# Two-layer transformer forward: FFN, attention, convolutions, cross-attention and PEER experts

A Trainium2 kernel in Tile, and a series of changes to it. Each change is traced through the code, then its result is given.

The kernel keeps the residual stream feature-major in `xT` and streams the projection weights through `raw` tiles, which `Weights.split` turns into F32R high and low halves on ScalarE and VectorE, except for the pieces named in `whole`. `mm3` sums three products of those halves in a PSUM bank, and `proj_fm` hands its banks to an evacuation function such as `cf_evac` or `gate_evac`. Generators in `background` (the `ada` modulations, `conv_cf`, `topk`) are advanced by `step` and `tick`, so that their VectorE work is traced in between the projections' own instructions. Tiles of one tag share `bufs` slots, and a tile's slot is freed when all of its accessors are done. The framework derives data order from tile accesses, while `issue_after` and `keep_in_program_order` only add issue order.

## The inputs

The reference program's inputs, by name, type and shape:

~~~text
x: float32 [1, 256, 1024]
c: float32 [1, 1024]
ada_w: float32 [2, 1024, 9216]
ada_b: float32 [2, 9216]
norm_g: float32 [2, 3, 1024]
ffn_w_in: float32 [2, 2, 1024, 5632]
ffn_w_out: float32 [2, 2, 2816, 1024]
a_w_qkv: float32 [1, 1024, 3072]
a_w_o: float32 [1, 1024, 1024]
a_lambda: float32 [1, 4, 64]
a_subln_g: float32 [1, 128]
rel_bias: float32 [32, 8]
kv_ada_w: float32 [1024, 2048]
kv_ada_b: float32 [2048]
kv_norm_g: float32 [1024]
kv_w: float32 [1024, 2048]
fgate_w: float32 [1024, 16]
fgate_b: float32 [16]
b_w_q: float32 [1, 1024, 1024]
b_w_o: float32 [1, 1024, 1024]
final_g: float32 [1024]
mem_2: float32 [1, 256, 1024]
norm_mix_g_2: float32 [1, 1024]
w_in_2: float32 [1, 1024, 7168]
cf_b_pw1_2: float32 [1, 2048]
sc_conv_w_2: float32 [1, 3, 1024]
sc_w_out_2: float32 [1, 1024, 1024]
cf_conv_w_2: float32 [1, 31, 1024]
cf_conv_b_2: float32 [1, 1024]
cf_ln_g_2: float32 [1, 1024]
cf_ln_b_2: float32 [1, 1024]
cf_w_pw2_2: float32 [1, 1024, 1024]
cf_b_pw2_2: float32 [1, 1024]
w_mix_out_2: float32 [1, 1024, 1024]
norm_xa_g_2: float32 [1, 1024]
norm_mem_g_2: float32 [1, 1024]
w_q_2: float32 [1, 1024, 1024]
w_kv_2: float32 [1, 1024, 2048]
w_xo_2: float32 [1, 1024, 1024]
norm_peer_g_2: float32 [1, 1024]
w_peer_q_2: float32 [1, 1024, 2048]
peer_subkeys_2: float32 [1, 2, 128, 128]
peer_u_2: float32 [1, 16384, 1024]
peer_v_2: float32 [1, 16384, 1024]
final_norm_g_2: float32 [1024]
~~~

## The kernel

This version passes the check below. Parts that the changes do not touch are left out, as marked.

~~~python
import math
from contextlib import ExitStack, nullcontext
import numpy as np
import concourse.bass as bass
import concourse.tile as tile
from concourse import mybir
from concourse._compat import with_exitstack
F32 = mybir.dt.float32
F32R = mybir.dt.float32r
BF16 = mybir.dt.bfloat16
U32 = mybir.dt.uint32
AF = mybir.ActivationFunctionType
ALU = mybir.AluOpType
PSUM = bass.MemoryType.PSUM
D = 1024
T = 256
KT = 8
FH = 2816
FKT = FH // 128
TE = T + 2
EPS = 1e-6
BIG = 1e30
NEG = -3.0e38
NB = 32
LAM0 = 0.8 - 0.6 * math.exp(-0.3 * 0)
VEC = {}
# ... lines 27 to 35 left out
NVEC = _n
def t5_bucket(rel):
    n = np.maximum(rel, 0)
    me = NB // 2
    nf = np.maximum(n, 1).astype(np.float32)
    large = me + (np.log(nf / me) / math.log(128 / me) * (NB - me)).astype(np.int32)
    return np.where(n < me, n, np.minimum(large, NB - 1))
@with_exitstack
def forward(ctx: ExitStack, tc: tile.TileContext, io, out, tap=None):
    nc = tc.nc
    pe, act, dve, pool, sync = nc.tensor, nc.scalar, nc.vector, nc.gpsimd, nc.sync
    const = ctx.enter_context(tc.tile_pool(name="const", bufs=1))
    xp = ctx.enter_context(tc.tile_pool(name="xp", bufs=1))
    hp = ctx.enter_context(tc.tile_pool(name="hp", bufs=1))
    ps = ctx.enter_context(tc.tile_pool(name="ps", bufs=4, space=PSUM))
    wkp = [None]
    BANKS = {"mm": 3, "lg": 2, "pt": 1, "po": 2}
    def bank(tag, shape):
        return ps.tile(shape, F32, tag=tag, name=tag, bufs=BANKS[tag])
    def mm_bank(shape):
        return bank("mm", shape)
    def work(tag, shape, dt=F32, bufs=2, pool_=None):
        return (pool_ or wkp[0]).tile(shape, dt, tag=tag, name=tag, bufs=bufs)
    cst = const.tile([128, 4, 128], F32, name="cst")
    vec = const.tile([128, NVEC], F32, name="vec")
    xT = xp.tile([128, KT, T], F32, name="xT")
    ones0 = const.tile([128, 256], F32, name="ones0")
    ones = ones0[:, 0:128]
    eps_c = const.tile([128, 1], F32, name="eps_c")
# ... lines 65 to 68 left out
    def v(name, i=0, n=1):
        c = VEC[name][0] + i
        return vec[:, c:c + n]
    class Weights:
        def __init__(self, pool_, raw_bufs, bufs):
            self.p, self.rb, self.b = pool_, raw_bufs, bufs
            self.raw = None
        def pieces(self, src, n=2048, whole=(), loads=1):
            raw = self.p.tile([128, 2048], F32, tag="raw", name="raw", bufs=self.rb)
            for i in range(loads):
                c = slice(i * n // loads, (i + 1) * n // loads)
                last_load[0] = sync.dma_start(out=raw[:, c], in_=src[:, c])
            o = 0
            while o < n:
                m = min(1024, n - o)
                yield (raw[:, o:o + m],) if o // 1024 in whole else self.split(raw[:, o:o + m], m)
                o += m
        def split(self, r, m):
            hi = self.p.tile([128, 1024], F32R, tag="whi", name="whi", bufs=self.b)
            lo = self.p.tile([128, 1024], F32R, tag="wlo", name="wlo", bufs=self.b)
            act.activation(hi[:, :m], r, AF.Copy)
            last_split[0] = dve.tensor_tensor(lo[:, :m], r, hi[:, :m], op=ALU.subtract)
            return hi, lo
    background = []
    gate = [None]
    last_load = [None]
    last_split = [None]
    paced = [False]
    rate = [1.0, 0.0]
    def after(ref):
        return tc.issue_after(ref[0].ins) if ref[0] is not None else nullcontext()
    def step(n=1):
        for _ in range(n):
            while background:
                try:
                    with after(last_split) if paced[0] else nullcontext():
                        next(background[0])
                    break
                except StopIteration:
                    background.pop(0)
    def tick():
        rate[1] += rate[0]
        while rate[1] >= 1.0:
            rate[1] -= 1.0
            step()
    def mm3(o, a, b, start, stop):
        pe.matmul(o, a[0], b[0], start=start, stop=False)
        pe.matmul(o, a[0], b[1], start=False, stop=False)
        pe.matmul(o, a[1], b[0], start=False, stop=stop)
    def tok(h, k, a=0, b=T):
        return h[0][:, k, a:b], h[1][:, k, a:b]
    def blk(piece, k, n=128):
        return piece[0][:, k * n:(k + 1) * n], piece[1][:, k * n:(k + 1) * n]
    def split_into(pair_hi, pair_lo, src, func=AF.Copy, **kw):
        act.activation(pair_hi, src, func, **kw)
        dve.tensor_tensor(pair_lo, src, pair_hi, op=ALU.subtract)
    class Stat:
        def __init__(self, on_pe=False):
            self.ps = bank("po", [128, 2, 128])
            self.acc = None
            self.k = 0
            self.on_pe = on_pe
        def sum(self, sq, first, last_):
            for t in range(2):
                o, b = (self.ps, ones0) if first and t == 0 else (self.ps[:, t, :], ones)
                pe.matmul(o, sq[:, t * 128:(t + 1) * 128], b, start=first and t == 0,
                          stop=last_ and t == 1, skip_group_check=True)
        def add(self, ap, scale=1.0):
            sq = work("sq", [128, T], bufs=3)
            act.activation(sq, ap, AF.Square, scale=scale)
            self.k += 1
            if self.on_pe:
                self.sum(sq, self.k == 1, self.k == KT)
            elif self.k == KT:
                self.sum(self.acc, True, False)
                self.sum(sq, False, True)
            elif self.acc is None:
                self.acc = sq
            else:
                acc = work("sqa", [128, T], bufs=3)
                pool.tensor_tensor(acc, self.acc, sq, op=ALU.add)
                self.acc = acc
        def rstd(self):
            r = work("rstd", [128, 2], bufs=3)
            act.activation(r, self.ps[:, :, 0], AF.Sqrt, scale=1.0 / D, bias=eps_c)
            dve.reciprocal(r, r)
            return r
        def rstd_after(self, r1):
            r = work("rstd", [128, 2], bufs=3)
            dve.tensor_tensor(r, r1, r1, op=ALU.mult)
            dve.tensor_tensor(r, self.ps[:, :, 0], r, op=ALU.mult)
            act.activation(r, r, AF.Sqrt, scale=1.0 / D, bias=eps_c)
            dve.reciprocal(r, r)
            return r
    def along_row(r):
        o = bank("pt", [128, T])
        for t in range(2):
            pe.matmul(o[:, t * 128:(t + 1) * 128], r[:, t:t + 1].to_broadcast([128, 128]), ident,
                      start=True, stop=True)
        return o
    def h_tiles():
        return (hp.tile([128, KT, TE], F32R, tag="hhi", name="hi"), hp.tile([128, KT, TE], F32R, tag="hlo", name="lo"))
    class Norm:
        def __init__(self, a, b=None, h=None):
            self.a, self.b = a, b
            self.h = h_tiles() if h is None else h
            if b is not None and h is None:
                hi, lo = (t[:, :, T:TE] for t in self.h)
                bb = b.unsqueeze(2).to_broadcast([128, KT, 2])
                act.activation(hi, bb, AF.Copy)
                dve.tensor_tensor(lo, bb, hi, op=ALU.subtract)
        def add(self, k):
            hi, lo = tok(self.h, k)
            act.activation(hi, xT[:, k, :], AF.Copy, scale=self.a[:, k:k + 1])
            dve.scalar_tensor_tensor(lo, xT[:, k, :], self.a[:, k:k + 1], hi, op0=ALU.mult, op1=ALU.subtract)
        def scaled_by(self, st, r=None):
            self.row = along_row(st.rstd() if r is None else r)
            self.row_s = const.tile([128, T], F32, tag="row", name="row", bufs=1)
            act.activation(self.row_s, self.row, AF.Copy)
            return self
# ... lines 189 to 205 left out
        def scale(self, keep=None, r=None):
            row = self.row if r is None else along_row(r)
            for k in range(KT):
                hi, lo = tok(self.h, k)
                t = work("nt", [128, T], bufs=3) if keep is None else keep[:, k, :]
                dve.scalar_tensor_tensor(t, xT[:, k, :], self.a[:, k:k + 1], row, op0=ALU.mult, op1=ALU.mult)
                if self.b is None:
                    split_into(hi, lo, t)
                else:
                    act.activation(hi, t, AF.Identity, bias=self.b[:, k:k + 1])
                    gate[0] = dve.scalar_tensor_tensor(lo, t, self.b[:, k:k + 1], hi, op0=ALU.add, op1=ALU.subtract)
    def fm_pair(p0, p1, h):
        o = [mm_bank([128, T]), mm_bank([128, T])]
        for k in range(KT):
            for oo, pp in zip(o, (p0, p1)):
                mm3(oo, blk(pp, k), tok(h, k), k == 0, k == KT - 1)
        return o
    def fm_one(p, h, h32=None):
        o = mm_bank([128, T])
        for k in range(KT):
            if len(p) == 1:
                pe.matmul(o, p[0][:, k * 128:(k + 1) * 128], h32[:, k, :], start=(k == 0), stop=(k == KT - 1))
                continue
            mm3(o, blk(p, k), tok(h, k), k == 0, k == KT - 1)
        return o
    def proj_fm(W, name, h, consume, c0=0, c1=None, whole=(), h32=None, ahead=None, norm=None, wide=False):
        src = io[name]
        for c in range(c0, src.shape[0] if c1 is None else c1):
            late = (norm is not None) + (norm is not None or wide) if c == c0 else norm is not None and c == c0 + 1
            it = iter(ahead) if ahead and c == c0 else W.pieces(src[c], whole=() if late else whole)
            if norm is not None and c == c0:
                o = norm.pair(next(it), next(it), keep=h32)
            elif late:
                o = fm_pair(next(it), next(it), h)
            else:
                o = (fm_one(p, h, h32) for p in it)
            for i, oo in enumerate(o):
                consume(2 * c + i, oo)
            tick()
    def proj_tm(W, src, h, dst, scale=None):
        o = [mm_bank([128, T]), mm_bank([128, T])]
        it = W.pieces(src)
        for half in range(2):
            p = next(it)
            for kk in range(4):
                k = half * 4 + kk
                for t in range(2):
                    mm3(o[t], tok(h, k, t * 128, t * 128 + 128),
                        blk(p, kk, 256), k == 0, k == KT - 1)
        for t in range(2):
            act.activation(dst[:, t, :], o[t], AF.Copy, scale=1.0 if scale is None else scale[:, t:t + 1])
        tick()
    wsk = ExitStack()
    wp = wsk.enter_context(tc.tile_pool(name="wp", bufs=1))
    wkp[0] = wsk.enter_context(tc.tile_pool(name="wk", bufs=1))
    W = Weights(wp, 3, 4)
    xkv = wsk.enter_context(tc.tile_pool(name="xkv", bufs=1))
    xa_k = xkv.tile([128, KT, T], F32, name="xa_k")
    xa_v = xkv.tile([128, 2, D], F32, name="xa_v")
    first = ExitStack()
    adap = first.enter_context(tc.tile_pool(name="adap", bufs=1))
    msk = ExitStack()
    memp = msk.enter_context(tc.tile_pool(name="memp", bufs=1))
    act.preload_act_table(AF.Sqrt)
    memT = memp.tile([128, KT, T], F32, name="memT")
    for k in (0, 4):
        sync.dma_start(out=memT[:, k:k + 4, :], in_=io["memT"][:, k:k + 4, :])
        if k == 0:
            sync.dma_start(out=vec, in_=io["vec"])
    mods = {}
    def ada_part(src, chunk0, bias, name):
        acc = const.tile([128, KT], F32, name=f"acc_{name}")
        for c in range(4):
            raw = adap.tile([128, 2, D], F32, tag="araw", name="araw", bufs=2)
            with after(last_load):
                sync.dma_start(out=raw, in_=src[chunk0 + c])
            for i in range(2):
                with after(last_split):
                    dve.tensor_tensor_reduce(
                        out=raw[:, i, :], in0=raw[:, i, :], in1=cb, scale=1.0, scalar=0.0,
                        op0=ALU.mult, op1=ALU.add, accum_out=acc[:, 2 * c + i:2 * c + i + 1])
            if c < 3:
                yield
        m = const.tile([128, KT], F32, name=f"mod_{name}")
        dve.tensor_tensor(m, acc, bias, op=ALU.add)
        kind = name[-3:-1]
        if kind == "sc":
            g = v("kv_norm_g", 0, 8) if name[0] == "k" else v(
                "norm_g", (int(name[0]) * 3 + int(name[-1]) - 1) * 8, 8)
            dve.scalar_tensor_tensor(m, m, 1.0, g, op0=ALU.add, op1=ALU.mult)
        elif kind == "gt" and name[-1] != "2":
            dve.tensor_scalar(m, m, 0.5, None, op0=ALU.mult)
        mods[name] = m
        yield
    def ada_all():
        parts = [f"{k}{n}" for n in (1, 2, 3) for k in ("sh", "sc", "gt")]
        for layer in range(2):
            if layer == 1:
                for i, nm in enumerate(("k_sh1", "k_sc1")):
                    yield from ada_part(io["kv_ada"], 4 * i, v("kv_ada_b", 8 * i, 8), nm)
            for i, nm in enumerate(parts):
                yield from ada_part(io[f"ada{layer}"], 4 * i, v("ada_b", 72 * layer + 8 * i, 8),
                                    f"{layer}_{nm}")
    ada = ada_all()
    background.append(ada)
    def mod(name):
        while name not in mods:
            next(ada)
        return mods[name]
    gm_ = v("norm_mem_g_2", 0, 8)
    hm = [memp.tile([128, KT, T], F32R, name=n) for n in ("mhi", "mlo")]
    st = Stat(on_pe=True)
    for k in range(KT):
        st.add(memT[:, k, :])
        hi, lo = tok(hm, k)
        act.activation(hi, memT[:, k, :], AF.Copy, scale=gm_[:, k:k + 1])
        dve.scalar_tensor_tensor(lo, memT[:, k, :], gm_[:, k:k + 1], hi, op0=ALU.mult, op1=ALU.subtract)
    ahead = list(W.pieces(io["w_xk"][0], loads=2))
    sync.dma_start(out=cst, in_=io["cst"])
    cb = adap.tile([128, D], F32, name="cb")
    sync.dma_start(out=cb, in_=bass.AP(tensor=io["c"].tensor, offset=io["c"].offset, ap=[[0, 128], [1, D]]))
    rm = st.rstd()
    act.activation(cb, cb, AF.Silu)
    rm_row = memp.tile([128, T], F32, name="rm_row")
    act.activation(rm_row, along_row(rm), AF.Copy)
    def xa_k_evac(n, o):
        dve.tensor_tensor(xa_k[:, n, :], o, rm_row, op=ALU.mult)
    proj_fm(W, "w_xk", hm, xa_k_evac, wide=True, ahead=ahead)
    sync.dma_start(out=xT, in_=io["xT"])
    for c in range(4):
        proj_tm(W, io["w_xv"][c], hm, xa_v[:, :, c * 256:(c + 1) * 256], scale=rm)
    msk.close()
    rate[0] = 0.6
    st = Stat(on_pe=True)
    for k in range(KT):
        st.add(xT[:, k, :])
    def residual(n, o, s, st, norm):
        dve.scalar_tensor_tensor(xT[:, n, :], o, s, xT[:, n, :], op0=ALU.mult, op1=ALU.add)
        st.add(xT[:, n, :])
        norm.add(n)
    def ffn(f, norm, gate, following, more=None, done=False):
        with tc.tile_pool(name="ff", bufs=1) as fp:
            ghi = fp.tile([128, FKT, T], F32R, name="ghi")
            glo = fp.tile([128, FKT, T], F32R, name="glo")
            src = io[f"ffn_in{f}"]
            h = norm.h
            for j in range(FKT):
                it = W.pieces(src[j])
                if j == 0 and not done:
                    og, ou = norm.pair(next(it), next(it))
                elif j < 2:
                    og, ou = fm_pair(next(it), next(it), h)
                else:
                    og = fm_one(next(it), h)
                    ou = fm_one(next(it), h)
                sg = work("sil", [128, T], bufs=2)
                act.activation(sg, og, AF.Silu)
                pr = work("pr", [128, T], bufs=2)
                dve.tensor_tensor(pr, sg, ou, op=ALU.mult)
                split_into(ghi[:, j, :], glo[:, j, :], pr)
                tick()
            tc.keep_in_program_order(act.preload_act_table(AF.Sqrt))
            s = mod(gate)
            st = Stat()
            nxt = following()
            src = io[f"ffn_out{f}"]
            def stream():
                for c in range(src.shape[0]):
                    for p in W.pieces(src[c]):
                        for k in range(8):
                            yield blk(p, k)
                    tick()
            wb = stream()
            for n in range(KT):
                o = mm_bank([128, T])
                for k in range(FKT):
                    mm3(o, next(wb), (ghi[:, k, :], glo[:, k, :]), k == 0, k == FKT - 1)
                residual(n, o, s[:, n:n + 1], st, nxt)
                if more is not None:
                    more.add(xT[:, n, :], scale=v("final_g", n))
        return st, nxt
    def norm_of(sc, sh):
        return Norm(mod(sc), mod(sh))
    norm = norm_of("0_sc1", "0_sh1")
    norm.scale(r=st.rstd())
    st, norm = ffn(0, norm, "0_gt1", lambda: norm_of("0_sc2", "0_sh2"), done=True)
    if tap:
        tap("x_ffn0", xT)
    rate[0] = 0.4
    with tc.tile_pool(name="aa", bufs=1) as ap_:
        h = norm.scaled_by(st).h
        V = ap_.tile([128, 2, D], F32, name="V")
        TB = ap_.tile([128, 8, 256], F32, name="TB")
        olo = ap_.tile([128, 8, 256], F32R, name="olo")
        qk = {}
        qz = [ap_.tile([128, 2, 256], F32, name=f"qz{i}") for i in range(4)]
        for t in qz:
            pool.memset(t[64:128, 0, :], 0.0)
            pool.memset(t[0:64, 1, :], 0.0)
        def a_q(n, o):
            t = qz[n % 4]
            for m in range(2):
                rows = slice(m * 64, m * 64 + 64)
                act.activation(t[rows, m, :], o[rows, :], AF.Copy, scale=-0.125)
            qk["q", n] = t
        def a_k(n, o):
            t = ap_.tile([128, 256], F32, tag="kT", name="kT", bufs=4)
            act.activation(t, o, AF.Copy)
            qk["k", n] = t
        def a_head(hd, ss):
            qT, kT = qk.pop(("q", hd)), qk.pop(("k", hd))
            e = ap_.tile([128, 2, 384], F32, tag="e", name="e", bufs=2)
            nmx = ap_.tile([128, 4], F32, tag="nmx", name="nmx", bufs=2)
            s = ap_.tile([128, 4], F32, tag="sm", name="sm", bufs=2)
# ... lines 420 to 430 left out
            rs = ap_.tile([128, 4], F32, tag="rs", name="rs", bufs=2)
            dve.reciprocal(rs, s)
            dve.tensor_scalar(rs[:, 2:4], rs[:, 2:4], nlam, None, op0=ALU.mult)
            w = ap_.tile([128, 384], F32, tag="w", name="w", bufs=2)
# ... lines 435 to 441 left out
            wT = ap_.tile([128, 384], F32, tag="wT", name="wT", bufs=2)
# ... lines 443 to 448 left out
            o = ap_.tile([128, 2, 128], F32, tag="on", name="on", bufs=4)
# ... lines 450 to 463 left out
        def a_v(c):
            proj_tm(W, io["a_v"][c], h, V[:, :, c * 256:(c + 1) * 256])
        late = []
        for g in range(4):
            proj_fm(W, "a_q", h, a_q, g, g + 1, norm=norm if g == 0 else None)
            proj_fm(W, "a_k", h, a_k, g, g + 1, wide=(g == 0))
            if g == 0:
                oh = ap_.tile([32, 384], F32, tag="w", name="oh", bufs=2)
                rb = ap_.tile([32, 8], F32, name="rb")
                sync.dma_start(out=oh, in_=io["t5"])
                sync.dma_start(out=rb, in_=io["rel_bias"])
                mrow = ap_.tile([8, 384], F32, tag="wT", name="mrow", bufs=2)
# ... lines 476 to 479 left out
                gneg = ap_.tile([8, 384], F32, tag="w", name="gneg", bufs=2)
                dve.scalar_tensor_tensor(gneg, pf, -1.0, mrow, op0=ALU.mult, op1=ALU.add)
                TF = ap_.tile([128, 8, 256], F32, tag="ohi", name="TF")
# ... lines 483 to 488 left out
                lamb = ap_.tile([128, 4, 64], F32, name="lamb")
                la = io["a_lambda"]
                sync.dma_start(out=lamb, in_=bass.AP(tensor=la.tensor, offset=la.offset, ap=[[0, 128], [64, 4], [1, 64]]))
                lj = ap_.tile([128, 64], F32, name="lj")
                ls = ap_.tile([128, 2], F32, name="ls")
# ... lines 494 to 496 left out
                le = ap_.tile([128, 2], F32, name="le")
                act.activation(le, ls, AF.Exp)
                nlam = ap_.tile([128, 1], F32, name="nlam")
                dve.tensor_tensor(nlam, le[:, 1:2], le[:, 0:1], op=ALU.subtract)
                dve.tensor_scalar(nlam, nlam, -LAM0, None, op0=ALU.add)
                g08 = ap_.tile([128, 1], F32, name="g08")
# ... lines 503 to 507 left out
                ohi = ap_.tile([128, 8, 256], F32R, tag="ohi", name="ohi")
            if g < 3:
                a_v(g + 1)
            ss = ap_.tile([128, 4], F32, tag="ss", name="ss", bufs=2)
# ... lines 512 to 516 left out
            rr = ap_.tile([128, 4], F32, tag="rr", name="rr", bufs=2)
# ... lines 518 to 535 left out
    bp = bsk.enter_context(tc.tile_pool(name="bp", bufs=1))
    kA = bp.tile([128, 16, T], F32, name="kA")
    vB = bp.tile([128, 2, D], F32, name="vB")
    FN = bp.tile([16, T], F32, name="FN")
# ... lines 540 to 542 left out
    with tc.tile_pool(name="kvp", bufs=1) as kp:
        hk = norm.scaled_by(st, r).h
        fg = kp.tile([128, KT, 16], F32, name="fg")
        fgh = kp.tile([128, KT, 16], F32R, name="fgh")
        fgl = kp.tile([128, KT, 16], F32R, name="fgl")
        fb = kp.tile([16, 1], F32, name="fb")
# ... lines 549 to 551 left out
        def k_evac(n, o):
            for i in range(2):
                act.activation(kA[0:64, 2 * n + i, :], o[64 * i:64 * i + 64, :], AF.Copy)
# ... lines 555 to 558 left out
        zb = kp.tile([16, T], F32, name="zb")
        dve.tensor_scalar(zb, z, fb, None, op0=ALU.add)
        az = kp.tile([16, T], F32, name="az")
# ... lines 562 to 565 left out
        lft = kp.tile([128, 2, 16], F32, name="lft")
# ... lines 567 to 574 left out
        FT = kp.tile([16, T], F32, name="FT")
# ... lines 576 to 588 left out
    with tc.tile_pool(name="ba", bufs=1) as ap_:
        h = norm.scaled_by(st).h
        ohi = ap_.tile([128, KT, 256], F32R, name="bohi")
        olo = ap_.tile([128, KT, 256], F32R, name="bolo")
        mask = ap_.tile([128, 256], F32, name="mask")
# ... lines 594 to 596 left out
        qA = ap_.tile([128, 16, T], F32, name="qA")
# ... lines 598 to 600 left out
        def b_q(n, o):
            for i in range(2):
                act.activation(qA[0:64, 2 * n + i, :], o[64 * i:64 * i + 64, :], AF.Copy, scale=-0.125)
        def b_pair(n):
            po = bank("po", [128, 2, 2, 128])
            o = ap_.tile([128, 2, 128], F32, tag="on", name="on", bufs=2)
            cols = slice(n * 128, n * 128 + 128)
            for i in range(2):
# ... lines 609 to 612 left out
                e = ap_.tile([128, 384], F32, tag="e", name="e", bufs=3)
                nmx = ap_.tile([128, 2], F32, tag="nmx", name="nmx", bufs=3)
                s_ = ap_.tile([128, 2], F32, tag="sm", name="sm", bufs=3)
# ... lines 616 to 625 left out
                wT = ap_.tile([128, 384], F32, tag="wT", name="wT", bufs=2)
# ... lines 627 to 650 left out
    gfm = const.tile([128, KT], F32, name="gfm")
# ... lines 652 to 662 left out
    def residual2(n, o, st, norm):
        dve.tensor_tensor(xT[:, n, :], o, xT[:, n, :], op=ALU.add)
        st.add(xT[:, n, :])
        norm.add(n)
    with tc.tile_pool(name="cv", bufs=1) as cp:
        h32 = cp.tile([128, KT, T], F32, name="h32")
        h = norm.scaled_by(st, r12).h
        cf = cp.tile([128, KT, 288], F32, name="cf")
        cfc = cp.tile([128, KT, T], F32, name="cfc")
        scx = cp.tile([128, KT, 258], F32, name="scx")
        gsc = cp.tile([128, KT, T], F32, name="gsc")
        gcf = cp.tile([128, KT, T], F32, name="gcf")
        pool.memset(cf[:, :, 0:30], 0.0)
        pool.memset(scx[:, :, 0:2], 0.0)
        ready = [0]
        def conv_cf():
            for i0 in range(0, KT, 2):
                while i0 + 1 >= ready[0]:
                    yield
                for j in range(31):
                    for i in (i0, i0 + 1):
                        w, o = v("cf_conv_w_2", i * 31 + j), cfc[:, i, :]
                        if j == 0:
                            dve.tensor_scalar(o, cf[:, i, 0:T], w, v("cf_conv_b_2", i), op0=ALU.mult, op1=ALU.add)
                            continue
                        dve.scalar_tensor_tensor(o, cf[:, i, j:j + T], w, o, op0=ALU.mult, op1=ALU.add)
                        yield
        held = {}
        def cf_evac(n, o):
            i = n // 2
            if n % 2 == 0:
                held["a"] = o
                return
            sg = work("sil", [128, T], bufs=2)
            act.activation(sg, o, AF.Sigmoid, bias=v("cf_b_pw1_2", 8 + i))
            dve.scalar_tensor_tensor(cf[:, i, 30:30 + T], held["a"], v("cf_b_pw1_2", i), sg,
                                     op0=ALU.add, op1=ALU.mult)
            ready[0] = i + 1
            step(4)
        def scx_evac(n, o):
            i = n // 2
            if n % 2 == 0:
                t = work("pr", [128, T], bufs=2)
                act.activation(t, o, AF.Copy)
                held["c"] = t
                return
            dve.tensor_tensor(scx[:, i, 2:2 + T], held["c"], o, op=ALU.mult)
            step(6)
        yhi = cp.tile([128, KT, T], F32R, tag="phi", name="yhi", bufs=2)
        ylo = cp.tile([128, KT, T], F32R, tag="plo", name="ylo", bufs=2)
        def scb_evac(i, o):
            t = cp.tile([128, T], F32, tag="sct", name="sct", bufs=2)
            act.activation(t, scx[:, i, 0:T], AF.Copy, scale=v("sc_conv_w_2", i * 3))
            for j in (1, 2):
                dve.scalar_tensor_tensor(t, scx[:, i, j:j + T], v("sc_conv_w_2", i * 3 + j), t,
                                         op0=ALU.mult, op1=ALU.add)
            dve.tensor_tensor(t, t, o, op=ALU.mult)
            split_into(yhi[:, i, :], ylo[:, i, :], t)
            step(4)
        def gate_evac(n, o):
            act.activation((gsc if n < 8 else gcf)[:, n % 8, :], o, AF.Sigmoid)
            step(4)
        conv = conv_cf()
        background.append(conv)
        proj_fm(W, "w_cf", h, cf_evac, norm=norm, h32=h32)
        proj_fm(W, "w_scx", h, scx_evac, whole=(1,), h32=h32)
        proj_fm(W, "w_scb", h, scb_evac, whole=(1,), h32=h32)
        proj_fm(W, "w_gate", h, gate_evac, 0, 4, whole=(1,), h32=h32)
        proj_fm(W, "w_gate", h, gate_evac, 4, 8)
        def sc_out(n, o):
            dve.tensor_tensor(gsc[:, n, :], gsc[:, n, :], o, op=ALU.mult)
            step(4)
        for _ in conv:
            pass
        background.clear()
        pm = bank("po", [128, T])
        for i in range(KT):
            pe.matmul(pm, ones, cfc[:, i, :], start=(i == 0), stop=(i == KT - 1))
        mu = cp.tile([128, T], F32, name="mu")
        act.activation(mu, pm, AF.Copy, scale=1.0 / D)
        st = Stat(on_pe=True)
        for i in range(KT):
            dve.tensor_tensor(cfc[:, i, :], cfc[:, i, :], mu, op=ALU.subtract)
            st.add(cfc[:, i, :])
        r = along_row(st.rstd())
        chi = cp.tile([128, KT, T], F32R, tag="phi", name="chi", bufs=2)
        clo = cp.tile([128, KT, T], F32R, tag="plo", name="clo", bufs=2)
        for i in range(KT):
            t = work("nt", [128, T], bufs=3)
            dve.tensor_tensor(t, cfc[:, i, :], r, op=ALU.mult)
            act.activation(cfc[:, i, :], t, AF.Silu, scale=v("cf_ln_g_2", i), bias=v("cf_ln_b_2", i))
            split_into(chi[:, i, :], clo[:, i, :], cfc[:, i, :])
        proj_fm(W, "sc_w_out", (yhi, ylo), sc_out)
        mhi = cp.tile([128, KT, T], F32R, tag="phi", name="mhi", bufs=2)
        mlo = cp.tile([128, KT, T], F32R, tag="plo", name="mlo", bufs=2)
        row = along_row(r1)
        for k in range(KT):
            dve.scalar_tensor_tensor(xT[:, k, :], xT[:, k, :], v("final_g", k), row, op0=ALU.mult, op1=ALU.mult)
        if tap:
            tap("x_first", xT)
        def pw2(n, o):
            dve.scalar_tensor_tensor(gcf[:, n, :], o, v("cf_b_pw2_2", n), gcf[:, n, :], op0=ALU.add, op1=ALU.mult)
            dve.tensor_tensor(gcf[:, n, :], gcf[:, n, :], gsc[:, n, :], op=ALU.add)
            split_into(mhi[:, n, :], mlo[:, n, :], gcf[:, n, :])
        proj_fm(W, "cf_w_pw2", (chi, clo), pw2, wide=True)
        st = Stat()
        tc.keep_in_program_order(act.preload_act_table(AF.Sqrt))
        norm = Norm(v("norm_xa_g_2", 0, 8))
        proj_fm(W, "w_mix_out", (mhi, mlo), lambda n, o: residual2(n, o, st, norm), wide=True)
    if tap:
        tap("x_conv", xT)
    h = norm.scaled_by(st).h
    with tc.tile_pool(name="xa", bufs=1) as ap_:
        pw = ctx.enter_context(tc.tile_pool(name="pw", bufs=1, side="right"))
        ohi = ap_.tile([128, KT, 256], F32R, name="xohi")
        olo = ap_.tile([128, KT, 256], F32R, name="xolo")
        qs = {}
        def x_q(n, o):
            t = ap_.tile([128, 256], F32, tag="qT", name="qT", bufs=4)
            act.activation(t, o, AF.Copy, scale=1.0 / 16)
            qs[n] = t
        def x_head(hd):
# ... lines 785 to 789 left out
            nmx = ap_.tile([128, 2], F32, tag="nmx", name="nmx", bufs=2)
            dve.tensor_reduce(nmx, lg, axis=mybir.AxisListType.X, op=ALU.max, negate=True)
            e = ap_.tile([128, 2, T], F32, tag="e", name="e", bufs=2)
            s_ = ap_.tile([128, 2], F32, tag="sm", name="sm", bufs=2)
# ... lines 794 to 802 left out
            wT = ap_.tile([128, 2, T], F32, tag="wT", name="wT", bufs=2)
            act.activation(wT, pt, AF.Copy)
            po = bank("po", [128, 2, T])
            for d in range(2):
                c = hd * 256 + d * 128
                for m in range(2):
                    pe.matmul(po[:, d, :], xa_v[:, m, c:c + 128], wT[:, m, :], start=(m == 0), stop=(m == 1))
            act.activation(ohi[:, 2 * hd:2 * hd + 2, :], po, AF.Copy)
            dve.tensor_tensor(olo[:, 2 * hd:2 * hd + 2, :], po, ohi[:, 2 * hd:2 * hd + 2, :], op=ALU.subtract)
        for g in range(4):
            proj_fm(W, "w_q_2", h, x_q, g, g + 1, norm=norm if g == 0 else None, wide=(g == 1))
            x_head(g)
        st = Stat()
        tc.keep_in_program_order(act.preload_act_table(AF.Sqrt))
        norm = Norm(v("norm_peer_g_2", 0, 8))
        proj_fm(W, "w_xo", (ohi, olo), lambda n, o: residual2(n, o, st, norm))
    if tap:
        tap("x_xa", xT)
    h = norm.scaled_by(st).h
    wsk.close()
    NI = 128
    MID = 64
    with tc.tile_pool(name="pe0", bufs=1) as p0:
        W = Weights(pw, 2, 3)
        S0 = p0.tile([128, MID, T], F32, name="S0")
        sel3 = p0.tile([128, 3, T], F32, name="sel3")
        def experts_u(e0, e1, evac):
            for c in range(e0 // 2, e1 // 2):
                for i, p in enumerate(W.pieces(io["peer_u"][c])):
                    evac(2 * c + i, fm_one(p, h))
        with tc.tile_pool(name="tk", bufs=1) as tk:
            wkp[0] = tk
            sk = tk.tile([128, 2, 128], F32, name="sk")
            sync.dma_start(out=sk, in_=io["subkeys"])
            SC = tk.tile([128, 2, 16, 128], F32, name="SC")
            tops = tk.tile([128, 2, 16, 16], F32, name="tops")
            topi = tk.tile([128, 2, 16, 16], U32, name="topi")
            todo = []
            qs = []
            def scores():
                n, q = qs.pop()
                pss = bank("lg", [128, 2, 128])
                for t in range(2):
                    pe.matmul(pss[:, t, :], q[:, t * 128:(t + 1) * 128], sk[:, n % 2, :], start=True, stop=True)
                act.activation(SC[:, :, n, :], pss, AF.Copy)
                todo.append(n)
            def q_evac(n, o):
                q = tk.tile([128, T], F32, tag="pq", name="pq", bufs=2)
                act.activation(q, o, AF.Copy)
                if qs:
                    scores()
                qs.append((n, q))
                step(1)
            def top16(src, val, idx):
                dve.max(out=val[:, 0:8], in_=src)
                dve.max_index(out=idx[:, 0:8], in_max=val[:, 0:8], in_values=src)
                dve.match_replace(out=src, in_to_replace=val[:, 0:8], in_values=src, imm_value=NEG)
                dve.max(out=val[:, 8:16], in_=src)
                dve.max_index(out=idx[:, 8:16], in_max=val[:, 8:16], in_values=src)
            def topk():
                for n in range(16):
                    while n not in todo:
                        yield
                    for t in range(2):
                        top16(SC[:, t, n, :], tops[:, t, n, :], topi[:, t, n, :])
                        yield
                iot = iota[:, 0:16].unsqueeze(1).unsqueeze(1).to_broadcast([128, 8, 16, 16])
                for t in range(2):
                    tv = tops[:, t].rearrange("p (h w) k -> p h w k", w=2)
                    ca = tk.tile([128, 8, 112], F32, tag="ca", name="ca", bufs=1)
                    for a0, a1, nb, c0 in ((0, 4, 16, 0), (4, 16, 4, 64)):
                        sh = [128, 8, a1 - a0, nb]
                        dve.tensor_tensor(
                            ca[:, :, c0:c0 + (a1 - a0) * nb].rearrange("p h (a b) -> p h a b", b=nb),
                            tv[:, :, 0, a0:a1].unsqueeze(3).to_broadcast(sh),
                            tv[:, :, 1, 0:nb].unsqueeze(2).to_broadcast(sh), op=ALU.add)
                    yield
                    fs = tk.tile([128, 8, 16], F32, tag="fs", name="fs", bufs=1)
                    fi = tk.tile([128, 8, 16], U32, tag="fi", name="fi", bufs=1)
                    for hd in range(8):
                        top16(ca[:, hd, :], fs[:, hd, :], fi[:, hd, :])
                        yield
                    topf = tk.tile([128, 16, 16], F32, tag="topf", name="topf", bufs=1)
                    dve.tensor_copy(topf, topi[:, t])
                    bits = tk.tile([128, 4, 8, 16], U32, tag="bits", name="bits", bufs=1)
                    for n, (op, c) in enumerate(((ALU.logical_shift_right, 4), (ALU.logical_shift_right, 2),
                                                 (ALU.bitwise_and, 12), (ALU.bitwise_and, 3))):
                        dve.tensor_scalar(bits[:, n], fi, c, None, op0=op)
                    ab = tk.tile([128, 2, 8, 16], F32, tag="ab", name="ab", bufs=1)
                    dve.scalar_tensor_tensor(ab[:, 0], bits[:, 1], -12.0, bits[:, 0], op0=ALU.add, op1=ALU.max)
                    dve.tensor_scalar(ab[:, 1], fi, 64.0, None, op0=ALU.is_lt)
                    dve.tensor_tensor(ab[:, 1], ab[:, 1], bits[:, 2], op=ALU.mult)
                    dve.tensor_tensor(ab[:, 1], ab[:, 1], bits[:, 3], op=ALU.add)
                    yield
                    res = tk.tile([128, 3, 128], F32, tag="res", name="res", bufs=1)
                    tf = topf.rearrange("p (h w) k -> p h w k", w=2)
                    for which in range(2):
                        eq = tk.tile([128, 8, 16, 16], F32, tag="eq", name="eq", bufs=1)
                        sh = [128, 8, 16, 16]
                        dve.tensor_tensor(eq, ab[:, which].unsqueeze(3).to_broadcast(sh), iot, op=ALU.is_equal)
                        yield
                        dve.tensor_tensor(eq, eq, tf[:, :, which, :].unsqueeze(2).to_broadcast(sh), op=ALU.mult)
                        yield
                        dve.tensor_reduce(res[:, which, :], eq.rearrange("p h k a -> p (h k) a"),
                                          axis=mybir.AxisListType.X, op=ALU.add)
                        yield
                    gt = res[:, 2, :].rearrange("p (a b) -> p a b", a=8)
                    dve.tensor_tensor(gt, fs, fs[:, :, 0:1].to_broadcast([128, 8, 16]), op=ALU.subtract)
                    act.activation(gt, gt, AF.Exp)
                    gs = tk.tile([128, 8], F32, tag="gs", name="gs", bufs=1)
                    dve.tensor_reduce(gs, gt, axis=mybir.AxisListType.X, op=ALU.add)
                    dve.reciprocal(gs, gs)
                    dve.tensor_tensor(gt, gt, gs.unsqueeze(2).to_broadcast([128, 8, 16]), op=ALU.mult)
                    yield
                    pt = bank("pt", [128, 3, 128])
                    for i in range(3):
                        pe.transpose(pt[:, i, :], res[:, i, :], ident)
                    act.activation(sel3[:, :, t * 128:(t + 1) * 128], pt, AF.Copy)
                    yield
            paced[0] = True
            tkg = topk()
            background.append(tkg)
            proj_fm(W, "w_peer_q", h, q_evac, norm=norm)
            def evac0(i, o):
                act.activation(S0[:, i, :], o, AF.Gelu)
                if qs:
                    scores()
                step(1)
            experts_u(0, MID, evac0)
            for _ in tkg:
                pass
            background.clear()
            if tap:
                tap("sel3", sel3)
        with tc.tile_pool(name="pe1", bufs=1) as p1:
            wkp[0] = p1
            S1 = p1.tile([128, NI - MID, T], F32, name="S1")
            def group(g, m):
                pg = bank("lg", [128, 4, 128])
                for j in range(4):
                    t = 4 * g + j
                    A = p1.tile([128, 128], F32, tag="va", name="ohA", bufs=4)
                    B = p1.tile([128, 128], F32, tag="vb", name="ohB", bufs=4)
# ... lines 946 to 978 left out
            xtok = hp.tile([128, 2, D], F32, tag="hhi", name="xtok")
# ... lines 980 to 986 left out
            for c in range(NI // 2):
                for i, p in enumerate(W.pieces(io["peer_v"][c])):
                    e = 2 * c + i
                    a = S0[:, e, :] if e < MID else S1[:, e - MID, :]
                    for t in range(2):
                        ph = p1.tile([128, 128], F32R, tag="va", name="vph", bufs=4)
                        pl = p1.tile([128, 128], F32R, tag="vb", name="vpl", bufs=4)
# ... lines 994 to 998 left out
            fin = W.p.tile([128, 2048], F32, tag="raw", name="fin", bufs=2)[:, :D]
# ... lines 1000 to 1002 left out
            for t in range(2):
                y = W.p.tile([128, D], F32, tag=("whi", "wlo")[t], name="y", bufs=3)
                s2 = p1.tile([128, 4], F32, tag="s2", name="s2", bufs=2)
                jk = W.p.tile([128, 2048], F32, tag="raw", name="jk", bufs=2)
# ... lines 1007 to 1017 left out
def _cols(a):
    a = np.asarray(a)
    return np.ascontiguousarray(a.reshape(-1, 128).T)
def _fm(w):
    n = w.shape[1]
    a = w.reshape(8, 128, n // 256, 2, 128).transpose(2, 1, 3, 0, 4)
    return np.ascontiguousarray(a).reshape(n // 256, 128, 2048)
def _tm(w):
    n = w.shape[1]
    a = w.reshape(8, 128, n // 256, 256).transpose(2, 1, 0, 3)
    return np.ascontiguousarray(a).reshape(n // 256, 128, 2048)
def _pairs(a, b):
    k, n = a.shape
    w = np.stack([a.reshape(k, n // 128, 128), b.reshape(k, n // 128, 128)], axis=2)
    return w.reshape(k, 2 * n)
def _ffn_out(w):
    a = w.reshape(FKT, 128, 8, 128).transpose(2, 0, 1, 3).reshape(8 * FKT // 16, 16, 128, 128)
    return np.ascontiguousarray(a.transpose(0, 2, 1, 3)).reshape(8 * FKT // 16, 128, 2048)
def _ada(w):
    n = w.shape[1]
    return np.ascontiguousarray(w.reshape(D, n // 256, 2, 128).transpose(1, 3, 2, 0))
# ... lines 1039 to 1091 left out
def program(arrays):
    import concourse.bacc as bacc
    nc = bacc.Bacc("TRN2", target_bir_lowering=False, num_devices=1)
    io = {n: nc.dram_tensor(n, a.shape, mybir.dt.from_np(a.dtype), kind="ExternalInput").ap()
          for n, a in arrays.items()}
    out = nc.dram_tensor("out", (T, D), F32, kind="ExternalOutput").ap()
    with tile.TileContext(nc) as tc:
        forward(tc, io, out)
    return nc
def kernel(**inputs):
    from concourse.bass_utils import run_bass_kernel_spmd
    arrays = layout(inputs)
    nc = program(arrays)
    r = run_bass_kernel_spmd(nc, [arrays], core_ids=[0])
    return r.results[0]["out"].reshape(1, T, D)
~~~

## The check

Each version is built for the chip and then run in the instruction-level simulator with its race detector on. The run must end, and the outputs must be finite and agree with the reference within bounds. A version can fail by a data race (a PSUM bank conflict among them), a semaphore race, a deadlock, NaN or inf, wrong values, a read of memory that it has not written, or a refusal by the build. The simulator fills memory that was never written with NaN and refuses most reads of bytes that still belong to an earlier tile. Tile gives a tile its slot at its first write; tiles of one tag take their slots in the order in which the code first writes them, while other ready work may be reordered; a deadlock over slots is found when the kernel is built.

## Change 1, to the kernel above

~~~diff
--- before.py
+++ after.py
@@ -280,7 +280,7 @@
             with after(last_load):
                 sync.dma_start(out=raw, in_=src[chunk0 + c])
             for i in range(2):
-                with after(last_split):
+                with after(gate):
                     dve.tensor_tensor_reduce(
                         out=raw[:, i, :], in0=raw[:, i, :], in1=cb, scale=1.0, scalar=0.0,
                         op0=ALU.mult, op1=ALU.add, accum_out=acc[:, 2 * c + i:2 * c + i + 1])
@@ -676,17 +676,15 @@
         pool.memset(scx[:, :, 0:2], 0.0)
         ready = [0]
         def conv_cf():
-            for i0 in range(0, KT, 2):
-                while i0 + 1 >= ready[0]:
+            for i in range(KT):
+                while i >= ready[0]:
                     yield
-                for j in range(31):
-                    for i in (i0, i0 + 1):
-                        w, o = v("cf_conv_w_2", i * 31 + j), cfc[:, i, :]
-                        if j == 0:
-                            dve.tensor_scalar(o, cf[:, i, 0:T], w, v("cf_conv_b_2", i), op0=ALU.mult, op1=ALU.add)
-                            continue
-                        dve.scalar_tensor_tensor(o, cf[:, i, j:j + T], w, o, op0=ALU.mult, op1=ALU.add)
-                        yield
+                dve.tensor_scalar(cfc[:, i, :], cf[:, i, 0:T], v("cf_conv_w_2", i * 31), v("cf_conv_b_2", i),
+                                  op0=ALU.mult, op1=ALU.add)
+                for j in range(1, 31):
+                    dve.scalar_tensor_tensor(cfc[:, i, :], cf[:, i, j:j + T], v("cf_conv_w_2", i * 31 + j),
+                                             cfc[:, i, :], op0=ALU.mult, op1=ALU.add)
+                    yield
         held = {}
         def cf_evac(n, o):
             i = n // 2
@@ -712,7 +710,7 @@
         ylo = cp.tile([128, KT, T], F32R, tag="plo", name="ylo", bufs=2)
         def scb_evac(i, o):
             t = cp.tile([128, T], F32, tag="sct", name="sct", bufs=2)
-            act.activation(t, scx[:, i, 0:T], AF.Copy, scale=v("sc_conv_w_2", i * 3))
+            dve.tensor_scalar(t, scx[:, i, 0:T], v("sc_conv_w_2", i * 3), None, op0=ALU.mult)
             for j in (1, 2):
                 dve.scalar_tensor_tensor(t, scx[:, i, j:j + T], v("sc_conv_w_2", i * 3 + j), t,
                                          op0=ALU.mult, op1=ALU.add)
@@ -725,13 +723,18 @@
         conv = conv_cf()
         background.append(conv)
         proj_fm(W, "w_cf", h, cf_evac, norm=norm, h32=h32)
+        row = along_row(r1)
+        for k in range(KT):
+            dve.scalar_tensor_tensor(xT[:, k, :], xT[:, k, :], v("final_g", k), row, op0=ALU.mult, op1=ALU.mult)
+        if tap:
+            tap("x_first", xT)
         proj_fm(W, "w_scx", h, scx_evac, whole=(1,), h32=h32)
         proj_fm(W, "w_scb", h, scb_evac, whole=(1,), h32=h32)
-        proj_fm(W, "w_gate", h, gate_evac, 0, 4, whole=(1,), h32=h32)
-        proj_fm(W, "w_gate", h, gate_evac, 4, 8)
+        proj_fm(W, "w_gate", h, gate_evac, whole=(1,), h32=h32)
         def sc_out(n, o):
             dve.tensor_tensor(gsc[:, n, :], gsc[:, n, :], o, op=ALU.mult)
             step(4)
+        proj_fm(W, "sc_w_out", (yhi, ylo), sc_out)
         for _ in conv:
             pass
         background.clear()
@@ -752,14 +755,8 @@
             dve.tensor_tensor(t, cfc[:, i, :], r, op=ALU.mult)
             act.activation(cfc[:, i, :], t, AF.Silu, scale=v("cf_ln_g_2", i), bias=v("cf_ln_b_2", i))
             split_into(chi[:, i, :], clo[:, i, :], cfc[:, i, :])
-        proj_fm(W, "sc_w_out", (yhi, ylo), sc_out)
         mhi = cp.tile([128, KT, T], F32R, tag="phi", name="mhi", bufs=2)
         mlo = cp.tile([128, KT, T], F32R, tag="plo", name="mlo", bufs=2)
-        row = along_row(r1)
-        for k in range(KT):
-            dve.scalar_tensor_tensor(xT[:, k, :], xT[:, k, :], v("final_g", k), row, op0=ALU.mult, op1=ALU.mult)
-        if tap:
-            tap("x_first", xT)
         def pw2(n, o):
             dve.scalar_tensor_tensor(gcf[:, n, :], o, v("cf_b_pw2_2", n), gcf[:, n, :], op0=ALU.add, op1=ALU.mult)
             dve.tensor_tensor(gcf[:, n, :], gcf[:, n, :], gsc[:, n, :], op=ALU.add)
@@ -838,20 +835,14 @@
             tops = tk.tile([128, 2, 16, 16], F32, name="tops")
             topi = tk.tile([128, 2, 16, 16], U32, name="topi")
             todo = []
-            qs = []
-            def scores():
-                n, q = qs.pop()
+            def q_evac(n, o):
+                q = tk.tile([128, T], F32, tag="pq", name="pq", bufs=2)
+                act.activation(q, o, AF.Copy)
                 pss = bank("lg", [128, 2, 128])
                 for t in range(2):
                     pe.matmul(pss[:, t, :], q[:, t * 128:(t + 1) * 128], sk[:, n % 2, :], start=True, stop=True)
                 act.activation(SC[:, :, n, :], pss, AF.Copy)
                 todo.append(n)
-            def q_evac(n, o):
-                q = tk.tile([128, T], F32, tag="pq", name="pq", bufs=2)
-                act.activation(q, o, AF.Copy)
-                if qs:
-                    scores()
-                qs.append((n, q))
                 step(1)
             def top16(src, val, idx):
                 dve.max(out=val[:, 0:8], in_=src)
@@ -925,8 +916,6 @@
             proj_fm(W, "w_peer_q", h, q_evac, norm=norm)
             def evac0(i, o):
                 act.activation(S0[:, i, :], o, AF.Gelu)
-                if qs:
-                    scores()
                 step(1)
             experts_u(0, MID, evac0)
             for _ in tkg:
~~~

This change orders the ada reductions after `gate`, runs `conv_cf` one row at a time, moves the `final_g` multiply of `xT` and the `sc_w_out` projection earlier, and issues the peer scores inside `q_evac`. Two things are to be checked: whether every read of the unscaled `xT` precedes its `final_g` multiply, and whether the `after(gate)` edges close no cycle with the `araw` slots.

Chunk 0 of the `w_cf` projection calls `norm.pair(next(it), next(it), keep=h32)`, so the norm over unscaled `xT` is traced inside that call. The multiply stands after it, and writes are ordered behind earlier reads of the same bytes. `w_scx`, `w_scb` and `w_gate` then take `h` and `h32`, and `conv_cf` reads `cf`. The next printed reader of `xT` is `residual2`, which wants it scaled once.

In the printed code `gate[0]` is `None` until `Norm.scale` sets it, and afterwards names a VectorE instruction already traced. That instruction reads `t`, `hi` and `self.b` and writes `lo`, and the instructions that it waits for on these tiles are all traced before it. With two `araw` slots, a third load waits for the reductions of the first, and those wait at most for an older gate. Every edge leads to earlier-traced work, so no circle closes.

For the moved projection, `yhi` and `ylo` are filled during `w_scb` and `gsc` during `w_gate`. `mhi`, the third `phi` tile on two slots, takes the slot of `yhi` after its last reader. `q_evac` now appends `n` in the same call, so draining `tkg` finds every score.

Verdict: it passes the check.

Result: the version passed the check.

## Change 2, on top of change 1

~~~diff
--- before.py
+++ after.py
@@ -723,14 +723,10 @@
         conv = conv_cf()
         background.append(conv)
         proj_fm(W, "w_cf", h, cf_evac, norm=norm, h32=h32)
-        row = along_row(r1)
-        for k in range(KT):
-            dve.scalar_tensor_tensor(xT[:, k, :], xT[:, k, :], v("final_g", k), row, op0=ALU.mult, op1=ALU.mult)
-        if tap:
-            tap("x_first", xT)
         proj_fm(W, "w_scx", h, scx_evac, whole=(1,), h32=h32)
         proj_fm(W, "w_scb", h, scb_evac, whole=(1,), h32=h32)
-        proj_fm(W, "w_gate", h, gate_evac, whole=(1,), h32=h32)
+        proj_fm(W, "w_gate", h, gate_evac, 0, 4, whole=(1,), h32=h32)
+        proj_fm(W, "w_gate", h, gate_evac, 4, 8)
         def sc_out(n, o):
             dve.tensor_tensor(gsc[:, n, :], gsc[:, n, :], o, op=ALU.mult)
             step(4)
~~~

This change deletes the block after the `w_cf` projection that multiplies `xT` by `final_g` and `row`, and splits the `w_gate` projection into two calls, the second without `whole`. Two things are to be checked: whether `xT` carries the `final_g` and `r1` scaling when `residual2` adds to it, and whether `h` still holds the split of `h32` for `w_gate` chunks 4 to 7.

In the version it starts from, one printed block multiplies `xT` by the final norm: `row = along_row(r1)` and eight `scalar_tensor_tensor` instructions with `v("final_g", k)`. The diff deletes that block and adds none. What follows does not touch `xT` until the `w_mix_out` projection at the end of the pool: the projections before it read `h`, `h32`, `yhi`/`ylo` and `chi`/`clo`, and `pw2` writes only `gcf`, `mhi` and `mlo`. Then `residual2` executes `dve.tensor_tensor(xT[:, n, :], o, xT[:, n, :], op=ALU.add)`, so the mixer output is added to the raw stream. `r1` differs per token and `final_g` per channel, so the sum has the wrong proportion of its two terms, and the later norm cannot cancel that.

The second `w_gate` call covers chunks 4 to 7, hence `n` from 8 to 15, which `gate_evac` writes to `gcf`. With `whole=()` every piece is a split pair, and `fm_one` runs `mm3` on `tok(h, k)`. The next `Norm` that takes the `hhi` and `hlo` slots is built later, so `h` is intact. This place holds, but cross-attention and everything behind it start from an unscaled `xT`, and the output values are wrong.

Verdict: it gives wrong values.

Result: the version gave wrong values.

~~~text
output 0 (1, 256, 1024): relative error 1.258e+00 (under 2e-2 is asked for); farthest at (0, 92, 695): -18.884702682495117 for 28.61441993713379
~~~

## Change 3, on top of change 1

~~~diff
--- before.py
+++ after.py
@@ -755,8 +755,14 @@
             dve.tensor_tensor(t, cfc[:, i, :], r, op=ALU.mult)
             act.activation(cfc[:, i, :], t, AF.Silu, scale=v("cf_ln_g_2", i), bias=v("cf_ln_b_2", i))
             split_into(chi[:, i, :], clo[:, i, :], cfc[:, i, :])
+        proj_fm(W, "sc_w_out", (yhi, ylo), sc_out)
         mhi = cp.tile([128, KT, T], F32R, tag="phi", name="mhi", bufs=2)
         mlo = cp.tile([128, KT, T], F32R, tag="plo", name="mlo", bufs=2)
+        row = along_row(r1)
+        for k in range(KT):
+            dve.scalar_tensor_tensor(xT[:, k, :], xT[:, k, :], v("final_g", k), row, op0=ALU.mult, op1=ALU.mult)
+        if tap:
+            tap("x_first", xT)
         def pw2(n, o):
             dve.scalar_tensor_tensor(gcf[:, n, :], o, v("cf_b_pw2_2", n), gcf[:, n, :], op0=ALU.add, op1=ALU.mult)
             dve.tensor_tensor(gcf[:, n, :], gcf[:, n, :], gsc[:, n, :], op=ALU.add)
~~~

This change inserts, after the `chi`/`clo` loop, a `sc_w_out` projection through `sc_out` and a multiply of `xT` by `final_g` and `along_row(r1)`. Two things are to be checked: whether `gsc` is multiplied by the `sc_w_out` result exactly once before `pw2` reads it, and whether `xT` receives the `final_g` and `r1` factors exactly once before `residual2`.

The version it starts from already calls `proj_fm(W, "sc_w_out", (yhi, ylo), sc_out)` before it drains `conv`. The diff keeps that call and adds the same one after the `chi`/`clo` loop. `yhi` and `ylo` still hold their `phi` and `plo` slots, since the second call still reads them, so both calls compute the same product. `sc_out` multiplies in place: `dve.tensor_tensor(gsc[:, n, :], gsc[:, n, :], o, op=ALU.mult)`. After two passes each row is gate times projection squared, and `pw2` adds that to `gcf`.

`xT` meets the same fault. The block after the `w_cf` projection already multiplied its eight rows by `v("final_g", k)` and the row of `r1`. The inserted block repeats it, again reading and writing `xT[:, k, :]`, so the factors stand squared when `residual2` adds the `w_mix_out` result.

Nothing stalls, because every slot is freed by instructions traced earlier. `gsc` is wrong first and the residual stream second; both enter `xT`, and the output has wrong values.

Verdict: it gives wrong values.

Result: the version gave wrong values.

~~~text
output 0 (1, 256, 1024): relative error 1.324e+00 (under 2e-2 is asked for); farthest at (0, 163, 566): 29.63669204711914 for -21.555797576904297
~~~

## Change 4, on top of change 1

~~~diff
--- before.py
+++ after.py
@@ -734,7 +734,6 @@
         def sc_out(n, o):
             dve.tensor_tensor(gsc[:, n, :], gsc[:, n, :], o, op=ALU.mult)
             step(4)
-        proj_fm(W, "sc_w_out", (yhi, ylo), sc_out)
         for _ in conv:
             pass
         background.clear()
~~~

This change deletes the call `proj_fm(W, "sc_w_out", (yhi, ylo), sc_out)` that stands before the draining of `conv`. Two things are to be checked: whether `gsc` holds the gate times the `sc_w_out` projection when `pw2` adds it to `gcf`, and whether the `phi` and `plo` slots of `yhi` and `ylo` are released for `mhi` and `mlo`.

`gate_evac` writes `gsc[:, n % 8, :]` with `AF.Sigmoid` for `n < 8`. The only printed instruction that later changes `gsc` is the one in `sc_out`, and the only caller that passes `sc_out` as `consume` is the deleted line. The function stays defined and is never called. `pw2` then executes `dve.tensor_tensor(gcf[:, n, :], gcf[:, n, :], gsc[:, n, :], op=ALU.add)`. It adds the bare sigmoid, a value between 0 and 1, where the gate times the short-convolution projection belongs. The split into `mhi` and `mlo` carries this sum through `w_mix_out` into `xT`.

For the slots, `yhi` and `chi` take the two `phi` slots, and `mhi` waits for `yhi`. The remaining accessors of `yhi` are the `split_into` instructions of `scb_evac`, all traced during `w_scb`, so its slot is freed; `ylo` likewise frees its `plo` slot. `conv` still drains, because `ready[0]` reached 8 during `w_cf`. The build and the run therefore end, every byte read is written, and the whole short-convolution branch is missing from the output values.

Verdict: it gives wrong values.

Result: the version gave wrong values.

~~~text
output 0 (1, 256, 1024): relative error 1.216e+00 (under 2e-2 is asked for); farthest at (0, 48, 296): 22.113576889038086 for -26.069623947143555
~~~

## Change 5, on top of change 1

~~~diff
--- before.py
+++ after.py
@@ -87,22 +87,17 @@
             hi = self.p.tile([128, 1024], F32R, tag="whi", name="whi", bufs=self.b)
             lo = self.p.tile([128, 1024], F32R, tag="wlo", name="wlo", bufs=self.b)
             act.activation(hi[:, :m], r, AF.Copy)
-            last_split[0] = dve.tensor_tensor(lo[:, :m], r, hi[:, :m], op=ALU.subtract)
+            dve.tensor_tensor(lo[:, :m], r, hi[:, :m], op=ALU.subtract)
             return hi, lo
     background = []
     gate = [None]
     last_load = [None]
-    last_split = [None]
-    paced = [False]
     rate = [1.0, 0.0]
-    def after(ref):
-        return tc.issue_after(ref[0].ins) if ref[0] is not None else nullcontext()
     def step(n=1):
         for _ in range(n):
             while background:
                 try:
-                    with after(last_split) if paced[0] else nullcontext():
-                        next(background[0])
+                    next(background[0])
                     break
                 except StopIteration:
                     background.pop(0)
@@ -273,6 +268,8 @@
         if k == 0:
             sync.dma_start(out=vec, in_=io["vec"])
     mods = {}
+    def after(ref):
+        return tc.issue_after(ref[0].ins) if ref[0] is not None else nullcontext()
     def ada_part(src, chunk0, bias, name):
         acc = const.tile([128, KT], F32, name=f"acc_{name}")
         for c in range(4):
@@ -910,7 +907,6 @@
                         pe.transpose(pt[:, i, :], res[:, i, :], ident)
                     act.activation(sel3[:, :, t * 128:(t + 1) * 128], pt, AF.Copy)
                     yield
-            paced[0] = True
             tkg = topk()
             background.append(tkg)
             proj_fm(W, "w_peer_q", h, q_evac, norm=norm)
~~~

This change removes `last_split` and `paced`, so that `step` advances background generators without an `issue_after` edge, and moves the definition of `after` below `mods`. Two things are to be checked: whether the `topk` instructions keep their data order and obtain their `bufs=1` slots without that edge, and whether every remaining use of `after` runs once it is defined and none needs the removed names.

The removed edge was an issue order only: it put a `topk` instruction behind an earlier-traced `lo` subtraction. Data order comes from the tiles. `top16` reads the row of `SC` that an activation wrote, and `match_replace` and the second `max` follow through the same bytes. Each `bufs=1` tag is used up before its next tile. `ca` of `t = 0` is last read by the eight `top16` calls, `eq` by its `tensor_reduce`, and `res` by three `pe.transpose` instructions, all traced before `t = 1` or the next `which` writes the tag again. A slot wait thus points only at earlier-traced work, and taking away an edge adds no wait.

`after` is a local of `forward`, and `ada_part` looks it up when its generator runs. `background.append(ada)` and the first `tick()`, in the `w_xk` projection, both come after the new definition. The printed uses are `after(last_load)` and `after(gate)`, and both lists still exist. `last_split` stood in `split` and `step`, `paced` in `step` and before `tkg = topk()`; all four places are edited, so no printed line looks up a removed name.

Verdict: it passes the check.

Result: the version passed the check.

## Change 6, on top of change 5

~~~diff
--- before.py
+++ after.py
@@ -318,7 +318,7 @@
         act.activation(hi, memT[:, k, :], AF.Copy, scale=gm_[:, k:k + 1])
         dve.scalar_tensor_tensor(lo, memT[:, k, :], gm_[:, k:k + 1], hi, op0=ALU.mult, op1=ALU.subtract)
     ahead = list(W.pieces(io["w_xk"][0], loads=2))
-    sync.dma_start(out=cst, in_=io["cst"])
+    sync.dma_start(out=ident, in_=io["cst"][:, 0, :])
     cb = adap.tile([128, D], F32, name="cb")
     sync.dma_start(out=cb, in_=bass.AP(tensor=io["c"].tensor, offset=io["c"].offset, ap=[[0, 128], [1, D]]))
     rm = st.rstd()
~~~

This change replaces the load of the whole `cst` tile by a load of `io["cst"][:, 0, :]` into `ident`. Two things are to be checked: whether every part of `cst` outside `ident` that later code reads has been written by then, and whether `ident` denotes exactly the slice `cst[:, 0, :]`.

`cst` is one tile of `[128, 4, 128]`, four blocks of 128 columns, and the version it starts from fills all four with `sync.dma_start(out=cst, in_=io["cst"])`. The new load has the source `io["cst"][:, 0, :]`, 128 columns on 128 partitions, so it writes one block. No other printed line writes `cst`, which leaves three blocks, 384 columns per partition, without any write. Those blocks hold constants that later code needs. `topk`, for instance, reads `iota[:, 0:16]` on all partitions, and no printed line writes it under that name, so the load of `cst` is its likely source.

`ident` is a `[128, 128]` operand: `along_row` uses it as the moving side of its matmuls, and `pe.transpose` as the identity. The load fits it in shape and is traced before `along_row(rm)`, its first reader in the printed code. Whichever block `ident` names, it is one of four, so this place cannot cover the others.

The first instruction that reads a block of `cst` outside `ident` meets bytes that were never written, and the simulator refuses that read.

Verdict: it reads memory that it has not written, or goes out of bounds.

Result: the version read memory that it had not written, or went out of bounds.

~~~text
RuntimeError: Attempt to read data for sbuf tensor cst_67 (id: 6) accessed memory that's uninitialized
~~~
